# A change to a kernel

A Trainium2 kernel in raw Bass. Each change is traced through the code before it is run; then its result is given, and at the end why.

## The inputs

From the reference program:

~~~python
D_MODEL = 1024
BATCH = 1
SEQ = 256
DEPTH = 2
CHUNK = 64
HEAD_DIM = 64
N_Q_HEADS = 8
N_KV_HEADS = 2
ATTN_WIDTH = N_Q_HEADS * HEAD_DIM
KV_WIDTH = N_KV_HEADS * HEAD_DIM
WINDOW = 128
WINDOW_CHUNKS = WINDOW // CHUNK
ROPE_DIM = HEAD_DIM // 4
ROPE_THETA = 500000.0
CONV_WIDTH = D_MODEL // 2
CONV_KERNEL = 31
SSM_WIDTH = D_MODEL // 2
SSM_GROUP = 16
SSM_GROUPS = SSM_WIDTH // SSM_GROUP
SSM_STATE = 64
N_BRANCH = 3
D_FF = -(-8 * D_MODEL // (3 * 256)) * 256
EPS = 1e-6
DT_MIN = 1e-3
DT_MAX = 1e-1
NEG_INF = -1e30
OFF_K = ATTN_WIDTH
OFF_V = OFF_K + KV_WIDTH
OFF_CA = OFF_V + KV_WIDTH
OFF_CB = OFF_CA + CONV_WIDTH
OFF_SU = OFF_CB + CONV_WIDTH
OFF_G = OFF_SU + SSM_WIDTH
IN_WIDTH = OFF_G + N_BRANCH * D_MODEL
kernel_name = "hybrid_swa_conformer_s5_adaln_trunk"
~~~

The reference program's inputs, by name, type and shape:

~~~text
x: float32 [1, 256, 1024]
c: float32 [1, 1024]
positions: int32 [1, 256]
w_mod: float32 [2, 1024, 6144]
b_mod: float32 [2, 6144]
norm1_g: float32 [2, 1024]
w_in: float32 [2, 1024, 5376]
attn_sinks: float32 [2, 8]
w_attn_o: float32 [2, 512, 1024]
conv_dw_w: float32 [2, 31, 512]
conv_dw_b: float32 [2, 512]
conv_ln_g: float32 [2, 512]
conv_ln_b: float32 [2, 512]
conv_pw_w: float32 [2, 512, 1024]
ssm_a_re: float32 [2, 32, 64]
ssm_a_im: float32 [2, 32, 64]
ssm_log_dt: float32 [2, 32]
ssm_b_re: float32 [2, 32, 64, 16]
ssm_b_im: float32 [2, 32, 64, 16]
ssm_c_re: float32 [2, 32, 16, 64]
ssm_c_im: float32 [2, 32, 16, 64]
ssm_d: float32 [2, 512]
ssm_glu_a: float32 [2, 512, 1024]
ssm_glu_b: float32 [2, 512, 1024]
w_out: float32 [2, 1024, 1024]
norm2_g: float32 [2, 1024]
w_ffn_in: float32 [2, 1024, 5632]
w_ffn_out: float32 [2, 2816, 1024]
final_norm_g: float32 [1024]
~~~

## The kernel

This version passes the check below. Parts that the changes do not touch are left out, as marked.

~~~python
from contextlib import ExitStack
import numpy as np
import concourse.bass as bass
from concourse import mybir
ALU = mybir.AluOpType
ACT = mybir.ActivationFunctionType
F32 = mybir.dt.float32
F32R = mybir.dt.float32r
I32 = mybir.dt.int32
AX_X = mybir.AxisListType.X
P = 128
D = 1024
T = 256
DEPTH = 2
DK = D // P
# ... lines 16 to 27 left out
NC = T // STEPS
DFF = 2816
# ... lines 30 to 34 left out
OFF_K, OFF_V, OFF_CA, OFF_CB, OFF_SU, OFF_G = 512, 640, 768, 1280, 1792, 2304
BC = 256
# ... lines 37 to 44 left out
M_SH1, M_SC1, M_G1, M_SH2, M_SC2, M_G2 = 0, 8, 16, 24, 32, 40
# ... lines 46 to 56 left out
NAMES = block_names()
NB = len(NAMES)
AT = {name: i for i, name in enumerate(NAMES)}
PAIRED, SINGLE = ("gs", "ga", "gc", "wo"), ("gla", "glb", "ao", "cp")
TILES = T // P
def n_units(name):
    kind, n = name
    return TILES if kind in SINGLE or kind in PAIRED and n % 2 else 1
# ... lines 65 to 68 left out
def plan_banks():
    bank_of, before, owner = {}, {}, {}
    for l in range(DEPTH):
        owner[4] = owner[5] = ("y", l)
        turn = 0
        for i, (kind, n) in enumerate(NAMES):
            if i in (WIDE.start, WIDE.stop):
                turn = 0
# ... lines 77 to 107 left out
PREP_AT = AT[("fg", 1)]
# ... lines 109 to 118 left out
N_RAW, N_HI, N_LO = 4, 3, 2
AHEAD = 2
# ... lines 121 to 129 left out
        elif i in NEXT_MOD_AT:
# ... lines 131 to 142 left out
    count, slot_of, landed, after = [0] * N_RAW, {}, {}, {}
    owner = [None] * N_RAW
    for n, item in enumerate(items):
# ... lines 146 to 150 left out
ITEMS, SLOT, LANDED, AFTER = plan_loads()
# ... lines 152 to 158 left out
class Steps:
    def __init__(self, sem):
        self.sem, self.n = sem, 0
    def __call__(self, ins):
        self.n += 1
        ins.then_inc(self.sem, 1)
        return self.n
def trunk(nc, A, out):
    with ExitStack() as ctx:
        def sb(name, shape, dt=F32):
            return ctx.enter_context(nc.sbuf_tensor(name, shape, dt))
        def sem(name):
            return ctx.enter_context(nc.semaphore(name))
        bank = [ctx.enter_context(nc.psum_tensor(f"bank{n}", [P, 512], F32)) for n in range(8)]
# ... lines 173 to 176 left out
        raw = [sb(f"raw{n}", [P, 2048]) for n in range(N_RAW)]
        whi = [sb(f"whi{n}", [P, 2048], F32R) for n in range(N_HI)]
        wlo = [sb(f"wlo{n}", [P, 2048], F32R) for n in range(N_LO)]
        x = sb("x", [P, TILES, D])
        h = sb("h", [P, DK, T])
        hhi = sb("hhi", [P, DK, T], F32R)
        hlo = sb("hlo", [P, DK, T], F32R)
        gate = sb("gate", [P, DK, T])
        gates = gate[:, :, :].rearrange("p a b -> p (a b)").rearrange("p (t n) -> p t n", t=TILES)
        bhi = sb("bhi", [P, 4, T], F32R)
        blo = sb("blo", [P, 4, T], F32R)
# ... lines 188 to 193 left out
        prod = sb("prod", [P, 4, T])
        m = gate[:, 4:8, :]
        u_ssm = sb("u_ssm", [P, CT, T])
        ys = u_ssm
        g2 = u_ssm[:, :, :].rearrange("p a b -> p (a b)")
        uc = sb("uc", [P, CT, PAD + T])
        yc = sb("yc", [P, CT, T])
        qT = h[:, 0:4, :]
        kT = sb("kT", [P, T])
        vv = sb("vv", [P, 3, P])
        rtmp = m[:, 0:2, :]
        pr = h[:, 4:6, :].rearrange("p a b -> p (a b)").rearrange("p (t k) -> p t k", t=4)
        pT = h[:, 6:8, :].rearrange("p a b -> p (a b)").rearrange("p (t k) -> p t k", t=4)
# ... lines 207 to 212 stand in the diff
        iota = sb("iota", [P, NC + 8])
        ident = sb("ident", [P, P])
        ones = sb("ones", [P, P])
        rot = sb("rot", [P, P])
# ... lines 217 to 221 left out
        crow = sb("crow", [DK, P])
        vec = [sb(f"vec{l}", [P, VROWS]) for l in range(DEPTH)]
        ldv = [sb(f"ldv{l}", [P, ST]) for l in range(DEPTH)]
        tapv = [sb(f"tapv{l}", [P, CT, TAPS]) for l in range(DEPTH)]
        sink = sb("sink", [P, DEPTH, NQ])
        modv = sb("modv", [P, 48])
        scale1 = sb("scale1", [P, DK])
        scale2 = sb("scale2", [P, DK])
        cact = sb("cact", [P, DK])
        cact32 = sb("cact32", [P, DK, 32])
# ... lines 232 to 244 left out
        mix = blx[:, 0:2048].rearrange("p (t n) -> p t n", t=TILES)
# ... lines 246 to 248 left out
        ss = sb("ss", [P, 2 * TILES])
        rb = sb("rb", [P, TILES])
        rt = sb("rt", [P, TILES])
# ... lines 252 to 258 left out
        s_c, s_const, s_const2, s_x = sem("c_landed"), sem("const_landed"), sem("late_const_landed"), sem("x_landed")
        s_bc = [sem(f"bc_landed{l}") for l in range(DEPTH)]
        s_rows = [sem(f"rows_landed{l}") for l in range(DEPTH)]
        s_land = [sem(f"raw_landed{n}") for n in range(N_RAW)]
        s_hi, s_unit, s_modused = sem("hi_ready"), sem("unit_ready"), sem("mod_weights_used")
        s_lo = {"pool": sem("lo_ready_pool"), "dve": sem("lo_ready_dve")}
        s_dve, s_act = sem("dve_step"), sem("act_step")
        s_out = sem("out_stored")
        ldt_spread, vec_tr, vec_cp, c_tr, silu_c, c_ready = (
# ... lines 268 to 275 stand in the diff
            sem(n) for n in "u_ready z_ready z_used s_ready y_ready y_used ys_hi ys_lo".split())
        qk_ready, rot_ready, rope_ready, vt_ready, v_ready = (
            sem(n) for n in "qk_ready rot_ready rope_ready vt_ready v_ready".split())
        sc_ready, mx_ready, ex_ready, pr_ready, pt_ready, pt_copied, pv_ready, at_copied, at_hi, at_lo = (
            sem(n) for n in "sc_ready mx_ready ex_ready pr_ready pt_ready pt_copied pv_ready at_copied at_hi at_lo".split())
        sigb_ready, uc_ready, conv_ready, csum_ready, mean_ready, cent_ready, csq_ready, cvar_ready, cstd_ready, cnorm_ready, csilu_ready, c_hi, c_lo = (
            sem(n) for n in "sigb_ready uc_ready conv_ready csum_ready mean_ready cent_ready csq_ready cvar_ready cstd_ready cnorm_ready csilu_ready c_hi c_lo".split())
        gate_ready, ao_read, cp_read, glsig_ready, gl_read, gl_mixed = (
            sem(n) for n in "gate_ready ao_read cp_read glsig_ready gl_read gl_mixed".split())
        x_mid, x_next, silu_ready, act_ready, act_hi, act_lo, ffn_sum = (
            sem(n) for n in "x_mid x_next silu_ready act_ready act_hi act_lo ffn_sum".split())
        prep_exp, prep_ang, prep_sin, bc_src, bc_tr, bc_cp, ca_ready, kt_ready, kf_zero, kf_ready = (
            sem(n) for n in "prep_exp prep_ang prep_sin bc_src bc_tr bc_cp ca_ready kt_ready kf_zero kf_ready".split())
        pos_copied, rope_ang, rope_sin, tab_ang, tab_sin, tab_ready = (
            sem(n) for n in "pos_copied rope_ang rope_sin tab_ang tab_sin tab_ready".split())
        fin_ready, fin_act, fin_dve = (
            sem(n) for n in "fin_ready fin_act fin_dve".split())
        w_in, w_ffn_in = A["w_in"], A["w_ffn_in"]
        def by_k(w, l):
# ... lines 295 to 300 stand in the diff
        def small_vectors(eng, l):
            for r0, n, name in ((R_N1, 8, "norm1_g"), (R_N2, 8, "norm2_g"), (R_DWB, 4, "conv_dw_b"),
                                (R_LNG, 4, "conv_ln_g"), (R_LNB, 4, "conv_ln_b"), (R_D, 4, "ssm_d")):
                eng.dma_start(rows[r0:r0 + n, :], A[name][l].rearrange("(r c) -> r c", c=P)).then_inc(s_rows[l], 16)
# ... lines 305 to 313 left out
        def load_x(eng):
            for j in range(2):
                eng.dma_start(x[:, j, :], A["x"][0, j * P:(j + 1) * P, :]).then_inc(s_x, 16)
# ... lines 317 to 319 left out
        def late_constants(eng):
            eng.dma_start(ones[:, :], A["c_ones"]).then_inc(s_const2, 16)
            eng.dma_start(rot[:, :], A["c_rot"]).then_inc(s_const2, 16)
            eng.dma_start(iota[:, :], A["c_iota"]).then_inc(s_const2, 16)
            eng.dma_start(posi, A["positions"].to_broadcast([P, T])).then_inc(s_const2, 16)
            eng.dma_start(sink[:, :, :], A["attn_sinks"].rearrange("(o l) q -> o l q", o=1).to_broadcast([P, DEPTH, NQ])).then_inc(s_const2, 16)
        @block.sync
        def _(sp):
            sp.dma_start(crow[:, :], A["c"].rearrange("b (r c) -> (b r) c", c=P)).then_inc(s_c, 16)
            sp.dma_start(ident[:, :], A["c_ident"]).then_inc(s_const, 16)
            sp.dma_start(consts[:, :], A["c_small"]).then_inc(s_const, 16)
            def main(l, i, dst):
# ... lines 332 to 334 left out
                if kind in ("su", "ca", "cb", "kv"):
                    c0 = {"su": OFF_SU, "ca": OFF_CA, "cb": OFF_CB, "kv": OFF_K}[kind] + BC * n
                    return [(k8, by_k(w_in, l)[:, :, c0:c0 + BC])]
                if kind in PAIRED:
                    w, c0 = (A["w_out"], 0) if kind == "wo" else (w_in, OFF_G + {"ga": 0, "gc": D, "gs": 2 * D}[kind])
                    u, part = divmod(n, 2)
# ... lines 341 to 350 left out
                if kind in ("fg", "fu"):
                    c0 = n * BC + (DFF if kind == "fu" else 0)
                    return [(k8, by_k(w_ffn_in, l)[:, :, c0:c0 + BC])]
                return [(dst.rearrange("p (k n) -> p k n", k=2), by_k(A["w_ffn_out"], l)[:, 2 * n:2 * n + 2, :])]
            for item in ITEMS:
                if item == ITEMS[1]:
                    load_x(sp)
                was = AFTER.get(item)
                if was and was[0] == "main":
                    e = lo_engine(was[2])
                    sp.wait_ge(s_lo[e], LO_NO[(was[1], was[2])] + 1)
                elif was:
                    sp.wait_ge(s_modused, MOD_NO[was] + 1)
                dst, landed, _ = landed_in(item)
                if item[0] == "mod":
                    _, l, ng, k = item
                    if k == 4 and (l, ng) != (0, 0):
                        sp.wait_ge(mod_tr, 3 * l + ng)
                        if ng != 1:
                            sp.wait_ge(g_tr, 4 * l + (2 if ng == 2 else 0))
# ... lines 371 to 377 stand in the diff
                        sp.dma_start(d, src).then_inc(landed, 16)
                    if item[1] == 0 and DEPTH > 1 and item[2] == AT[("fg", 0)]:
                        sp.wait_ge(c_lo, 1)
                        b_and_c(sp, 1)
                    if item[1:] == (DEPTH - 1, AT[("fg", 0)]):
                        sp.wait_ge(s_ready, 2 * DEPTH)
                        sp.dma_start(final_g, A["final_norm_g"].rearrange("(o n) -> o n", o=1).to_broadcast([P, D])).then_inc(s_final_g, 16)
            for n in range(4):
                j, c = divmod(n, 2)
# ... lines 387 to 390 left out
        def _(pe):
            mm = nc.tensor.matmul
            def hi_lo(o, w_hi, w_lo, a_hi, a_lo, start, stop):
                mm(o, w_hi, a_hi, start=start, stop=False, skip_group_check=True)
                mm(o, w_hi, a_lo, start=False, stop=False, skip_group_check=True)
                return mm(o, w_lo, a_hi, start=False, stop=stop, skip_group_check=True)
            def unit_bank(l, i, n=0):
# ... lines 398 to 414 left out
                return bank[BANK_OF[(l, i, n)]]
            def mod_block(l, ng, k):
                item = ("mod", l, ng, k)
                weights, landed, value = landed_in(item)
                pe.wait_ge(landed, value)
                if MOD_NO[item] == 0:
                    pe.wait_ge(c_ready, 1)
                elif k == 0:
                    pe.wait_ge(mod_ready, MOD_NO[item] // DK)
                for q in range(4):
                    last = mm(b_mod[32 * q:32 * q + 32, :], cact32[:, k, :], weights[:, q * 512:(q + 1) * 512],
                              start=(k == 0), stop=(k == DK - 1), skip_group_check=True)
                last.then_inc(s_modused, 1)
            def mod_columns(n):
                pe.wait_ge(mod_row, n + 1)
                for j in range(4):
                    last = mm(b_mod[:, 4 * j:4 * j + 4], modrow[:, j * P:(j + 1) * P], consts[:, 0:4], start=(j == 0), stop=(j == 3), skip_group_check=True)
                last.then_inc(mod_tr, 1)
            def g_rows(l, ng, half):
                pe.wait_ge(mod_row, 3 * l + ng + 1)
                if ng == 1 and half == 0:
                    pe.wait_ge(v_ready, l + 1)
                else:
# ... lines 438 to 454 stand in the diff
                    pe.wait_ge(hlo_ready, H_PER_LAYER * l + H0["wo"] + g - 1)
                n, t = divmod(g, TILES)
                for k in range(4):
                    last = nc.tensor.transpose((b_s, b_t)[g % 2][:, k * P:(k + 1) * P], mix[:, t, (4 * n + k) * P:(4 * n + k + 1) * P], ident[:, :])
                last.then_inc(mixt_ready, 1)
            def ssm_in(l):
                pe.wait_ge(u_ready, 2 * l + 2)
                pe.wait_ge(bc_cp, ROUNDS * (l + 1))
                if l == 0:
                    pe.wait_ge(kf_ready, 1)
                for k in range(CT):
                    for a in range(2):
                        for j in range(STEPS):
                            for q in range(4):
                                r = slice(32 * q, 32 * q + 32)
                                o = b_z[q][:, (2 * k + a) * NC:(2 * k + a + 1) * NC]
                                last = mm(o, bl[r, a, STEPS - 1 - j, k, :], u_ssm[r, k, j * NC:(j + 1) * NC],
                                          start=(k == 0 and a == 0 and j == 0), stop=(j == STEPS - 1), skip_group_check=True)
                last.then_inc(z_ready, 1)
            def ssm_within(l):
                pe.wait_ge(kf_ready, l + 1)
# ... lines 476 to 480 left out
            def ssm_out(l, half):
                pe.wait_ge(s_ready, 2 * l + half + 1)
                s = state[half].rearrange("p a (q c n) -> p a q c n", q=2, c=CT)
                for k in range(CT):
                    for j in range(STEPS):
                        c0 = (k % 2) * T + j * NC
# ... lines 487 to 586 left out
            def main_block(l, i, middle):
                kind, n = NAMES[i]
                mi = l * NB + i
                W, V = whi[mi % N_HI], wlo[mi % N_LO]
                pe.wait_ge(s_lo[lo_engine(i)], LO_NO[(l, i)] + 1)
                w8 = [w[:, :].rearrange("p (k n) -> p k n", k=DK) for w in (W, V)]
                w4 = [w[:, :].rearrange("p (k n) -> p k n", k=4) for w in (W, V)]
                if n == 0 and kind in ("su", "fg"):
                    o = unit_bank(l, i)
                    for k in range(DK):
                        done = H_PER_LAYER * l + H0[kind] + k + 1
                        pe.wait_ge(hlo_ready, done)
# ... lines 599 to 613 left out
                elif kind in PAIRED:
                    part = n % 2
                    for t in range(TILES):
                        o = bank[BANK_OF[(l, i - 1, t)]] if part else unit_bank(l, i, t)
                        tok = slice(t * P, (t + 1) * P)
                        if kind == "wo" and n < 2:
                            pe.wait_ge(hlo_ready, H_PER_LAYER * l + H0["wo"] + 2 * part + t + 1)
# ... lines 621 to 629 left out
                elif kind == "fo":
                    w2 = [w[:, :].rearrange("p (k n) -> p k n", k=2) for w in (W, V)]
                    pe.wait_ge(act_lo, l * NF + n + 1)
                    for t in range(TILES):
                        tok = slice(t * P, (t + 1) * P)
                        for half in range(2):
                            cols = slice(half * 512, (half + 1) * 512)
                            for k in range(2):
                                a = (n % 2) * 2 + k
                                last = hi_lo(bank[4 + 2 * t + half][:, :], bhi[:, a, tok], blo[:, a, tok], w2[0][:, k, cols], w2[1][:, k, cols],
                                             n == 0 and k == 0, n == NF - 1 and k == 1)
                            if n == NF - 1 and (t, half) != (TILES - 1, 1):
# ... lines 642 to 645 left out
                else:
                    o = unit_bank(l, i)
                    for c in range(2):
                        for k in range(DK):
                            st = [w[:, k, c * P:(c + 1) * P] for w in w8]
                            last = hi_lo(o[:, c * T:(c + 1) * T], st[0], st[1], hhi[:, k, :], hlo[:, k, :], k == 0, k == DK - 1)
                        if c == 0:
                            middle()
                    last.then_inc(s_unit, 1)
            def small_columns(l):
                pe.wait_ge(s_rows[l], 16 * N_ROWS)
# ... lines 657 to 662 stand in the diff
                    last = nc.tensor.transpose(b_y[:, 256 + c * 32:256 + c * 32 + TAPS], taps[:, c * P:(c + 1) * P], ident[0:TAPS, 0:TAPS])
                last.then_inc(vec_tr, 1)
            def side(l, t):
                if t == ROPE_Q_AT:
# ... lines 667 to 688 left out
                if l + 1 < DEPTH and t in ROUND_AT[l + 1]:
                    for n in ROUND_AT[l + 1][t]:
                        prep_round(l + 1, n)
                if l + 1 < DEPTH and t == TAPS_AT[l + 1]:
# ... lines 693 to 698 left out
                    conv_stat(l, int(t == CONV_VAR_AT))
            pe.wait_ge(s_const, 32)
            pe.wait_ge(s_c, 16)
            nc.tensor.transpose(b_mod[:, 0:DK], crow[:, :], ident[0:DK, 0:DK]).then_inc(c_tr, 1)
# ... lines 703 to 720 stand in the diff
                        mod_columns(n)
                    if NAMES[i] in (("su", 0), ("fg", 0)):
                        behind_norm(l, i)
                    else:
                        for m3 in mods_at(l, i):
                            mod_block(*m3)
# ... lines 727 to 732 stand in the diff
            late_constants(pool)
            pool.wait_ge(s_modused, 5)
            b_and_c(pool, 0)
            nc.gpsimd.memset(kf[:, :, :, :], 0.0).then_inc(kf_zero, 1)
            for l in range(DEPTH):
                for i in range(NB):
                    if lo_engine(i) != "pool":
                        continue
                    mi = l * NB + i
                    pool.wait_ge(s_hi, mi + 1)
                    if mi >= N_LO:
                        pool.wait_ge(s_unit, used(mi - N_LO))
                    nc.gpsimd.tensor_tensor(wlo[mi % N_LO][:, :], raw[SLOT[("main", l, i)]][:, :], whi[mi % N_HI][:, :].bitcast(F32),
                                            ALU.subtract).then_inc(s_lo["pool"], 1)
        @block.scalar
        def _(act):
# ... lines 749 to 752 left out
            def hi(mi):
                if mi >= DEPTH * NB:
                    return
                item = ("main", *divmod(mi, NB))
                act.wait_ge(s_land[SLOT[item]], LANDED[item])
                if mi >= N_HI:
                    act.wait_ge(s_unit, used(mi - N_HI))
                fn(whi[mi % N_HI][:, :], raw[SLOT[item]][:, :], ACT.Copy).then_inc(s_hi, 1)
            def unit(l, i, n=0):
                act.wait_ge(s_unit, l * UNITS + UNIT0[i] + n + 1)
                return bank[BANK_OF[(l, i, n)]][:, :]
            def square(n, t, half):
                if n == 0:
                    act.wait_ge(s_x, 32)
                elif n % 2:
                    act.wait_ge(x_mid, 4 * (n // 2) + 2 * half + t + 1)
                else:
                    act.wait_ge(x_next, 4 * (n // 2 - 1) + 2 * t + half + 1)
                c = 2 * t + half
                fn(h[:, 2 * c:2 * c + 2, :], x[:, t, half * 512:(half + 1) * 512].rearrange("p (a b) -> p a b", a=2), ACT.Square,
                   accum_out=ss[:, c:c + 1]).then_inc(sq_ready, 1)
            def root(n, t):
                act.wait_ge(rb_ready, TILES * n + t + 1)
# ... lines 776 to 784 stand in the diff
                fn(hhi[:, 4 * n:4 * n + 4, t * P:(t + 1) * P], (b_s, b_t)[g % 2][:, :].rearrange("p (k q) -> p k q", k=4), ACT.Copy).then_inc(hhi_ready, 1)
            def g_copy(l, ng, half):
                act.wait_ge(g_tr, 4 * l + 2 * (ng - 1) + half + 1)
                dst = g1 if ng == 1 else g2
                act.wait_ge(s_ready, 2 * l + 2)
                act.wait_ge(ys_lo, l + 1)
                fn(dst[:, half * 512:(half + 1) * 512], b_y[:, :], ACT.Copy).then_inc(g_ready, 1)
# ... lines 792 to 798 left out
            def round_copy(l, n):
                act.wait_ge(bc_tr, ROUNDS * l + n + 1)
                src = round_bank(l, n)[:, :]
                if n < B_ROUNDS:
                    a, t = divmod(n, STEPS)
                    fn(bl[:, a, t], src.rearrange("p (c n) -> p c n", c=CT), ACT.Copy).then_inc(bc_cp, 1)
                else:
                    a = n - B_ROUNDS
                    fn(ct[:, a], src.rearrange("p (s o) -> p s o", s=ST), ACT.Copy, scale=(1.0, -1.0)[a]).then_inc(bc_cp, 1)
            def taps_copy(l):
# ... lines 809 to 813 left out
                last.then_inc(kf_ready, 1)
            def table(l):
# ... lines 816 to 822 left out
                fn(cos, cos, ACT.Identity, scale=-2.0, bias=ones[:, 0:1]).then_inc(tab_ready, 1)
# ... lines 824 to 831 left out
            def probs_copy(l, r):
                act.wait_ge(pt_ready, 4 * l + r + 1)
                fn(pT[:, :, :], b_t[:, :].rearrange("p (t q) -> p t q", t=4), ACT.Copy).then_inc(pt_copied, 1)
            def att_copy(l, r):
# ... lines 836 to 838 left out
                fn(att[p, :, j * P:(j + 1) * P], b_t[p, :].rearrange("p (t q) -> p t q", t=4), ACT.Copy).then_inc(at_copied, 1)
            def att_hi(l):
                act.wait_ge(at_copied, 4 * (l + 1))
                act.wait_ge(s_unit, used(l * NB + AT[("gla", 1)]))
                fn(bhi[:, :, :], att, ACT.Copy).then_inc(at_hi, 1)
            def conv_mean(l):
                act.wait_ge(csum_ready, l + 1)
                fn(mean[:, :], b_t[:, 0:T], ACT.Copy, scale=1.0 / CW).then_inc(mean_ready, 1)
                act.wait_ge(cent_ready, l + 1)
                fn(uc[:, :, 0:T], yc[:, :, :], ACT.Square).then_inc(csq_ready, 1)
            def conv_silu(l):
                act.wait_ge(cvar_ready, l + 1)
                fn(mean[:, :], b_t[:, T:2 * T], ACT.Sqrt, bias=consts[:, 7:8], scale=1.0 / CW).then_inc(cstd_ready, 1)
# ... lines 852 to 856 left out
                act.wait_ge(s_unit, used(l * NB + AT[("ao", 1)]))
                fn(bhi[:, :, :], yc[:, :, :], ACT.Copy).then_inc(c_hi, 1)
            def ssm_hi(l):
                act.wait_ge(y_used, l + 1)
                fn(bhi[:, :, :].rearrange("p k (n j) -> p k n j", j=STEPS), ys[:, :, :].rearrange("p k (j n) -> p k n j", j=STEPS),
                   ACT.Copy).then_inc(ys_hi, 1)
            def post(l, i):
                kind, n = NAMES[i]
                two = slice(2 * n, 2 * n + 2)
                if kind == "su":
                    fn(u_ssm[:, two, :].rearrange("p k (j n) -> p k n j", j=STEPS), unit(l, i).rearrange("p (k n j) -> p k n j", k=2, j=STEPS),
                       ACT.Copy).then_inc(u_ready, 1)
                elif kind == "q":
                    fn(qT[:, two, :], halves(unit(l, i)), ACT.Copy).then_inc(qk_ready, 1)
                elif kind == "kv":
                    b = unit(l, i)
                    fn(kT[:, :], b[:, 0:T], ACT.Copy)
                    fn(vT[:, :], b[:, T:2 * T], ACT.Copy).then_inc(qk_ready, 1)
# ... lines 875 to 878 left out
                elif kind in ("ga", "gc", "gs"):
# ... lines 880 to 882 left out
                    for t in range(TILES):
# ... lines 884 to 889 left out
                        fn(gates[:, t, u * 512:(u + 1) * 512], bank[BANK_OF[(l, i - 1, t)]][:, :], ACT.Sigmoid).then_inc(gate_ready, 1)
                elif kind == "glb":
                    for t in range(TILES):
# ... lines 893 to 896 left out
                elif kind == "fg":
# ... lines 898 to 900 left out
                    a = 2 * (n % 2)
                    fn(gate[:, a:a + 2, :], halves(b), ACT.Silu).then_inc(silu_ready, 1)
                elif kind == "wo":
# ... lines 904 to 909 stand in the diff
                        act.wait_ge(s_unit, used(l * NB + AT[("fo", n - 2)]))
                    a = 2 * (n % 2)
                    fn(bhi[:, a:a + 2, :], gate[:, a:a + 2, :], ACT.Copy).then_inc(act_hi, 1)
            def side(l, t):
# ... lines 914 to 938 left out
                if l + 1 < DEPTH and t in ROUND_AT[l + 1]:
                    for n in ROUND_AT[l + 1][t]:
                        round_copy(l + 1, n)
                if l + 1 < DEPTH and t == TABLE_AT[l + 1]:
                    table(l + 1)
                if l + 1 < DEPTH and t == TAPS_AT[l + 1]:
# ... lines 945 to 949 left out
            fn(cact[:, :], b_mod[:, 0:DK], ACT.Silu).then_inc(silu_c, 1)
            for t in range(TILES):
                for half in range(2):
# ... lines 953 to 958 stand in the diff
            hi(1)
            norm_hi(0, 4, DK)
            for l in range(DEPTH):
                for i in range(NB):
# ... lines 963 to 975 stand in the diff
                            prep(l + 1)
                    if (l, i) == (0, 2):
                        act.wait_ge(rope_ang, 1)
                        fn(sinr[:, :], tmp[:, 0, :], ACT.Sin)
# ... lines 980 to 992 stand in the diff
                fn(gates[:, t, 0:512], gates[:, t, 0:512], ACT.Copy, scale=rt[:, t:t + 1]).then_inc(fin_act, 1)
        @block.vector
        def _(dve):
# ... lines 996 to 1001 left out
            def rows4(ap, n):
                return ap.rearrange("p (o t) -> p o t", o=1).to_broadcast([P, n, T])
            def halves(ap):
# ... lines 1005 to 1018 stand in the diff
            def reduce_angle(dst, src, k):
                then(V.tensor_scalar(k, src, 1.0 / TWO_PI, ROUND, ALU.mult, ALU.add))
                then(V.tensor_scalar(k, k, ROUND, None, ALU.subtract))
                then(V.scalar_tensor_tensor(out=dst, in0=k, scalar=-C1, in1=src, op0=ALU.mult, op1=ALU.add))
                then(V.scalar_tensor_tensor(out=dst, in0=k, scalar=-C2, in1=dst, op0=ALU.mult, op1=ALU.add))
                then(V.scalar_tensor_tensor(out=dst, in0=k, scalar=-C3, in1=dst, op0=ALU.mult, op1=ALU.add))
                return V.tensor_scalar(dst, dst, PI_LOW, -PI_LOW, ALU.min, ALU.max)
            EARLY = ("ao", "cp", "gla", "wo")
            dt, th, dr, turn, ang, turns, nre, d1, d2, fre, fim, t1, t2 = (small[:, n, :] for n in range(13))
# ... lines 1028 to 1033 left out
            def discretize(l):
# ... lines 1035 to 1039 left out
                then(reduce_angle(ang, th, turn))
# ... lines 1041 to 1045 left out
                tt(pw[:, 1], pw[:, 1], pw[:, 5], ALU.subtract).then_inc(prep_ang, 1)
# ... lines 1047 to 1119 left out
            def table(l):
# ... lines 1121 to 1125 left out
                tt(a, a, k, ALU.subtract).then_inc(tab_ang, 1)
# ... lines 1127 to 1130 left out
            def mod_vectors(l, ng):
                n = 3 * l + ng
                dve.wait_ge(mod_tr, n + 1)
                c0 = 16 * ng
                V.tensor_copy(modv[:, c0:c0 + 16].rearrange("p (q j) -> p j q", q=4), b_mod[:, 0:16].rearrange("p (j q) -> p j q", q=4)).then_inc(mod_ready, 1)
                dve.wait_ge(mod_ready, n + 1)
                if ng != 1:
                    s, m0, r0 = (scale1, M_SC1, R_N1) if ng == 0 else (scale2, M_SC2, R_N2)
                    V.scalar_tensor_tensor(out=s[:, :], in0=modv[:, m0:m0 + DK], scalar=1.0, in1=vec[l][:, r0:r0 + DK], op0=ALU.add,
                                           op1=ALU.mult).then_inc(scale_ready, 1)
                    dve.wait_ge(scale_ready, 2 * l + (ng == 2) + 1)
            def mod_bias(n):
                dve.wait_ge(s_bias, 16 * (n + 1))
                dve.wait_ge(s_modused, DK * (n + 1))
                tt(modrow[:, :], b_mod[:, :], modrow[:, :], ALU.add).then_inc(mod_row, 1)
            def part_sum(n, t):
                dve.wait_ge(sq_ready, 4 * n + (t if n % 2 else 2 * t) + 1)
                V.tensor_scalar(rb[:, t:t + 1], ss[:, 2 * t:2 * t + 1], 1.0 / D, EPS, ALU.mult, ALU.add).then_inc(rb_ready, 1)
            def root(n, t):
                dve.wait_ge(rms_ready, TILES * n + t + 1)
                last = V.reciprocal(rt[:, t:t + 1], rt[:, t:t + 1])
                if n < 2 * DEPTH:
                    then(last)
                    last = V.tensor_scalar(rinv[:, t * P:(t + 1) * P], ident[:, :], rt[:, t:t + 1], None, ALU.mult)
# ... lines 1155 to 1169 stand in the diff
                tok = slice(t * P, (t + 1) * P)
                tt(hlo[:, 4 * n:4 * n + 4, tok], (b_s, b_t)[g % 2][:, :].rearrange("p (k q) -> p k q", k=4),
                   hhi[:, 4 * n:4 * n + 4, tok].bitcast(F32), ALU.subtract).then_inc(hlo_ready, 1)
            def rope(l, c):
# ... lines 1174 to 1176 left out
                q = qT[:, 2 * c:2 * c + 2, :] if c < 2 else kT[:, :].rearrange("p (o t) -> p o t", o=1)
                step(V.tensor_tensor(rtmp[:, 0:w, :], src, rows4(sinr[:, :], w), ALU.mult))
                then(V.tensor_tensor(q, q, rows4(cosr[:, :], w), ALU.mult))
                V.tensor_tensor(q, q, rtmp[:, 0:w, :], ALU.add).then_inc(rope_ready, 1)
# ... lines 1181 to 1184 left out
            def softmax_max(l, r):
                n = 4 * l + r
                j, g = divmod(r, 2)
# ... lines 1188 to 1201 left out
            def att_lo(l):
                dve.wait_ge(at_hi, l + 1)
                V.tensor_tensor(blo[:, :, :], att, bhi[:, :, :].bitcast(F32), ALU.subtract).then_inc(at_lo, 1)
            def ssm(l, half):
# ... lines 1206 to 1235 left out
                tt(s[:, 1], s2[:, 0], c2[:, 1], ALU.add).then_inc(s_ready, 1)
# ... lines 1237 to 1255 left out
            def conv_center(l):
                dve.wait_ge(mean_ready, l + 1)
                V.tensor_tensor(yc[:, :, :], yc[:, :, :], rows4(mean[:, :], 4), ALU.subtract).then_inc(cent_ready, 1)
            def conv_norm(l):
# ... lines 1260 to 1263 left out
                V.tensor_tensor(blo[:, :, :], yc[:, :, :], bhi[:, :, :].bitcast(F32), ALU.subtract).then_inc(c_lo, 1)
            def ssm_lo(l):
                dve.wait_ge(ys_hi, l + 1)
                in_time = "p k (n j) -> p k n j"
                tt(blo[:, :, :].rearrange(in_time, j=STEPS), ys[:, :, :].rearrange("p k (j n) -> p k n j", j=STEPS),
                   bhi[:, :, :].bitcast(F32).rearrange(in_time, j=STEPS), ALU.subtract).then_inc(ys_lo, 1)
            def post(l, i, parts=(0, 1)):
                kind, n = NAMES[i]
                if kind == "ca":
                    b = unit(l, i)
                    dve.wait_ge(sigb_ready, 2 * l + n + 1)
                    V.tensor_tensor(uc[:, 2 * n:2 * n + 2, PAD:PAD + T], halves(b), tmp[:, :, :], ALU.mult).then_inc(uc_ready, 1)
                    dve.wait_ge(uc_ready, 2 * l + n + 1)
                elif kind in ("ao", "cp", "gla"):
                    for t in parts:
# ... lines 1279 to 1293 left out
                        else:
                            tt(flat(tmp), b, gates[:, t, cols], ALU.mult).then_inc(cp_read, 1)
                            dve.wait_ge(cp_read, v)
                            tt(mix[:, t, cols], mix[:, t, cols], flat(tmp), ALU.add).then_inc(mixed, 1)
                            dve.wait_ge(mixed, v)
                elif kind == "wo":
# ... lines 1300 to 1303 left out
                    for t in parts:
                        v = 4 * l + 2 * u + t + 1
                        dve.wait_ge(s_unit, l * UNITS + UNIT0[i] + t + 1)
                        if t == 0 and u == 0:
                            dve.wait_ge(g_ready, 4 * l + 2)
                        tt(flat(tmp), bank[BANK_OF[(l, i - 1, t)]][:, :], g1[:, cols], ALU.mult).then_inc(wo_read, 1)
                        dve.wait_ge(wo_read, v)
                        tt(x[:, t, cols], x[:, t, cols], flat(tmp), ALU.add).then_inc(x_mid, 1)
                        dve.wait_ge(x_mid, v)
                        if u == 0:
                            part_sum(2 * l + 1, t)
                elif kind == "fu":
# ... lines 1316 to 1321 left out
                    V.tensor_tensor(blo[:, a, :], gate[:, a, :], bhi[:, a, :].bitcast(F32), ALU.subtract).then_inc(act_lo, 1)
                elif kind == "fo" and n == NF - 1:
                    dve.wait_ge(g_ready, 4 * l + 4)
                    for t in range(TILES):
                        for half in range(2):
                            c = 2 * t + half
                            v = 4 * l + c + 1
                            cols = slice(half * 512, (half + 1) * 512)
                            if c < 3:
                                dve.wait_ge(ffn_sum, 3 * l + c + 1)
                            else:
                                dve.wait_ge(s_unit, used(l * NB + i))
                            tt(flat(tmp), bank[4 + c][:, :], g2[:, cols], ALU.mult).then_inc(fo_read, 1)
                            dve.wait_ge(fo_read, v)
                            tt(x[:, t, cols], x[:, t, cols], flat(tmp), ALU.add).then_inc(x_next, 1)
                            dve.wait_ge(x_next, v)
                            if half == 0:
                                part_sum(2 * l + 2, t)
                            if l == DEPTH - 1:
# ... lines 1341 to 1350 stand in the diff
                V.tensor_copy(tapv[l][:, :, :], b_y[:, 256:384].rearrange("p (c k) -> p c k", c=CT)[:, :, 0:TAPS]).then_inc(vec_cp, 1)
            def side(l, t):
                if t == ROPE_Q_AT:
# ... lines 1354 to 1381 left out
                if l + 1 < DEPTH and t == TABLE_AT[l + 1]:
                    table(l + 1)
                for a in range(2):
                    if l + 1 < DEPTH and t == POWERS_AT[l + 1][a]:
                        c_powers(l + 1, a)
                if l + 1 < DEPTH and t == DECAY_AT[l + 1]:
# ... lines 1388 to 1397 left out
            V.tensor_copy(cact32[:, :, :], bcast(cact[:, :], 32)).then_inc(c_ready, 1)
            for t in range(TILES):
                part_sum(0, t)
# ... lines 1401 to 1406 stand in the diff
            discretize(0)
            b_factor(0)
            lo(0)
            mod_bias(0)
            mod_vectors(0, 0)
            norm(0, "su", 0, scale1, M_SH1)
            lo(1)
            b_source(0, 0)
            for l in range(DEPTH):
                for i in range(NB):
                    for n in mod_ends_at(l, i - 2):
                        mod_vectors(*divmod(n, 3))
# ... lines 1419 to 1421 left out
                    if NAMES[i][0] in EARLY:
                        post(l, i, (0,))
                    side(l, 2 * i + 1)
                    if (l, i) == (0, 2):
# ... lines 1426 to 1430 left out
                        then(V.tensor_scalar(cosr[:, :], cosr[:, :], -2.0, 1.0, ALU.mult, ALU.add))
                    if l + 1 < DEPTH:
                        if i == PREP_AT - 1:
                            small_vectors_in(l + 1)
                        if i == PREP_AT:
                            discretize(l + 1)
                        if i == PREP_AT + 1:
                            b_factor(l + 1)
                        if i in B_AT[l + 1]:
# ... lines 1440 to 1459 stand in the diff
                V.tensor_scalar(gates[:, t, 512:1024], gates[:, t, 512:1024], rt[:, t:t + 1], None, ALU.mult).then_inc(fin_dve, 1)
_INS = ("x", "c", "positions", "w_mod", "b_mod", "norm1_g", "w_in", "attn_sinks", "w_attn_o", "conv_dw_w", "conv_dw_b",
        "conv_ln_g", "conv_ln_b", "conv_pw_w", "ssm_a_re", "ssm_a_im", "ssm_log_dt", "ssm_b_re", "ssm_b_im", "ssm_c_re",
# ... lines 1463 to 1469 left out
    half = ROPE_DIM // 2
# ... lines 1471 to 1483 left out
def kernel(**inputs):
# ... lines 1485 to 1488 left out
    A = {n: nc.dram_tensor(f"in_{n}", a.shape, mybir.dt.from_np(a.dtype), kind="ExternalInput").ap() for n, a in arrays.items()}
# ... lines 1490 to 1493 left out
~~~

## The check

Each version is built for the chip and then run in the instruction-level simulator with its race detector on. The run must end, and the outputs must be finite and agree with the reference within bounds. A version can fail by a data race, a semaphore race, a deadlock, NaN or inf, wrong values, a read of memory that it has not written, or a refusal by the build. The simulator fills memory that was never written with NaN and refuses most reads of bytes that still belong to an earlier tile.

## Change 1, to the kernel above

~~~diff
--- before.py
+++ after.py
@@ -207,6 +207,7 @@
         tmp = sb("tmp", [P, 2, T])
         rinv = sb("rinv", [P, T])
         vT = mean = rinv
+        rinv_rows = kT
         modrow = sb("modrow", [P, 512])
         cosr = sb("cosr", [P, T])
         sinr = sb("sinr", [P, T])
@@ -268,8 +269,8 @@
             sem(n) for n in "ldt_spread vec_tr vec_cp c_tr silu_c c_ready".split())
         row_zero, s_bias, mod_row, mod_tr, mod_ready, scale_ready, g_tr, g_ready = (
             sem(n) for n in "row_zero bias_landed mod_row mod_tr mod_ready scale_ready g_tr g_ready".split())
-        sq_ready, rb_ready, rms_ready, diag_ready, xt_ready, h_full, hhi_ready, hlo_ready = (
-            sem(n) for n in "sq_ready rb_ready rms_ready diag_ready xt_ready h_full hhi_ready hlo_ready".split())
+        sq_ready, rb_ready, rms_ready, diag_ready, xt_ready, rinv_spread, rinv_copied, h_full, hhi_ready, hlo_ready = (
+            sem(n) for n in "sq_ready rb_ready rms_ready diag_ready xt_ready rinv_spread rinv_copied h_full hhi_ready hlo_ready".split())
         mixed, mixt_ready, wo_read, fo_read, s_final_g = (
             sem(n) for n in "mixed mixt_ready wo_read fo_read final_g_landed".split())
         u_ready, z_ready, z_used, s_ready, y_ready, y_used, ys_hi, ys_lo = (
@@ -295,6 +296,11 @@
             return w[l].rearrange("(k p) n -> p k n", p=P)
         def landed_in(item):
             return raw[SLOT[item]][:, :], s_land[SLOT[item]], LANDED[item]
+        def turned_x(n, k):
+            b = (1, 3, 4, 5) if n and n % 2 == 0 else (4, 5, 6, 7)
+            return bank[b[k // 2]][:, (k % 2) * T:(k % 2 + 1) * T]
+        def rinv_bank(n):
+            return bank[1 if n == 0 else 3 if n % 2 else 6]
         def round_bank(l, n):
             return b_y if l else (b_s, b_t)[n % 2]
         block = ctx.enter_context(nc.Block())
@@ -371,7 +377,7 @@
                         load_bias(sp, l, ng)
                     sp.dma_start(dst, A["w_mod"][l, k * P:(k + 1) * P, ng * MODC:(ng + 1) * MODC]).then_inc(landed, 16)
                 else:
-                    if item[1:] == (0, PREP_AT) and DEPTH > 1:
+                    if item[1:] == (0, AT[("gc", 3)]) and DEPTH > 1:
                         sp.wait_ge(gl_read, 4)
                         small_vectors(sp, 1)
                     for d, src in main(item[1], item[2], dst):
@@ -438,17 +444,24 @@
                     pe.wait_ge(g_ready, 4 * l + 2 * (ng - 1) + half)
                 r = 32 * (2 * (ng - 1) + half)
                 mm(b_y[:, :], ones[r:r + 1, :], modrow[r:r + 1, :], start=True, stop=True, skip_group_check=True).then_inc(g_tr, 1)
-            def turn(n):
-                for t in range(TILES):
-                    pe.wait_ge(diag_ready, TILES * n + t + 1)
-                    if t == 0 and n and n % 2 == 0:
-                        pe.wait_ge(fo_read, 2 * n)
-                    for k in range(DK):
-                        c0 = (k % 2) * T + t * P
-                        last = mm(bank[4 + k // 2][:, c0:c0 + P], x[:, t, k * P:(k + 1) * P], rinv[:, t * P:(t + 1) * P],
-                                  start=True, stop=True, skip_group_check=True)
-                        if t == TILES - 1:
-                            last.then_inc(xt_ready, 1)
+            def turn_part(n, t, half):
+                if n == 0:
+                    pe.wait_ge(s_x, 32)
+                elif n % 2:
+                    pe.wait_ge(x_mid, 4 * (n // 2) + 2 * half + t + 1)
+                else:
+                    pe.wait_ge(x_next, 4 * (n // 2 - 1) + 2 * t + half + 1)
+                    if t == 0 and half == 0:
+                        pe.wait_ge(kf_ready, n // 2 + 1)
+                for k in range(4 * half, 4 * half + 4):
+                    last = nc.tensor.transpose(turned_x(n, k)[:, t * P:(t + 1) * P], x[:, t, k * P:(k + 1) * P], ident[:, :])
+                last.then_inc(xt_ready, 1)
+            def spread_rinv(n, t):
+                pe.wait_ge(diag_ready, TILES * n + t + 1)
+                if n % 2:
+                    pe.wait_ge(g_ready, 4 * (n // 2) + 4)
+                mm(rinv_bank(n)[:, t * P:(t + 1) * P], ones[:, :], rinv[:, t * P:(t + 1) * P], start=True, stop=True,
+                   skip_group_check=True).then_inc(rinv_spread, 1)
             def mix_turn(l, g):
                 pe.wait_ge(mixed, 4 * l + g + 1)
                 if g >= 2:
@@ -657,6 +670,7 @@
                 pe.wait_ge(ldt_spread, l + 1)
                 if l:
                     pe.wait_ge(g_ready, 4 * l)
+                    pe.wait_ge(rinv_copied, 2 * l)
                 nc.tensor.transpose(b_y[:, 0:VROWS], rows, ident[0:VROWS, 0:VROWS])
                 nc.tensor.transpose(b_y[:, P:P + ST], ldtr, ident[0:ST, 0:ST])
                 for c in range(CT):
@@ -703,18 +717,34 @@
             for k in range(DK):
                 mod_block(0, 0, k)
                 if k == 4:
-                    turn(0)
+                    pe.wait_ge(s_const2, 16 * 5)
+                    for t in range(TILES):
+                        for half in range(2):
+                            turn_part(0, t, half)
+                    for t in range(TILES):
+                        spread_rinv(0, t)
                 if k == 5:
                     small_columns(0)
-            pe.wait_ge(s_const2, 16 * 5)
             mod_columns(0)
             def behind_norm(l, i):
                 n = 2 * l + (NAMES[i][0] == "fg")
                 mods = mods_at(l, i)
-                if n:
+                if n % 2:
+                    turn_part(n, 0, 1)
                     for m3 in mods:
                         mod_block(*m3)
-                    turn(n)
+                    spread_rinv(n, 0)
+                    turn_part(n, 1, 1)
+                    spread_rinv(n, 1)
+                elif n:
+                    turn_part(n, 0, 0)
+                    turn_part(n, 0, 1)
+                    for m3 in mods:
+                        mod_block(*m3)
+                    turn_part(n, 1, 0)
+                    spread_rinv(n, 0)
+                    turn_part(n, 1, 1)
+                    spread_rinv(n, 1)
             for l in range(DEPTH):
                 for i in range(NB):
                     for n in mod_ends_at(l, i - 2):
@@ -727,6 +757,9 @@
                     side(l, 2 * i)
                     if i == PREP_AT - 1 and l + 1 < DEPTH:
                         small_columns(l + 1)
+                    if NAMES[i] == ("wo", 3):
+                        for t in range(TILES):
+                            turn_part(2 * l + 1, t, 0)
                     main_block(l, i, lambda: side(l, 2 * i + 1))
         @block.gpsimd
         def _(pool):
@@ -776,9 +809,13 @@
                 act.wait_ge(sq_ready, 4 * n + 3 + t if n % 2 else 4 * n + 2 * t + 2)
                 fn(rt[:, t:t + 1], ss[:, 2 * t + 1:2 * t + 2], ACT.Sqrt, bias=rb[:, t:t + 1], scale=1.0 / D).then_inc(rms_ready, 1)
             def norm_hi(n, k0, k1):
+                shift = M_SH2 if n % 2 else M_SH1
                 for k in range(k0, k1):
                     act.wait_ge(h_full, DK * n + k + 1)
-                    fn(hhi[:, k, :], h[:, k, :], ACT.Copy).then_inc(hhi_ready, 1)
+                    fn(hhi[:, k, :], h[:, k, :], ACT.Identity, bias=modv[:, shift + k:shift + k + 1]).then_inc(hhi_ready, 1)
+            def rinv_copy(n):
+                act.wait_ge(rinv_spread, TILES * (n + 1))
+                fn(rinv_rows[:, :], rinv_bank(n)[:, 0:T], ACT.Copy).then_inc(rinv_copied, 1)
             def mix_hi(l, g):
                 n, t = divmod(g, TILES)
                 act.wait_ge(mixt_ready, 4 * l + g + 1)
@@ -904,6 +941,8 @@
                     if n % 2:
                         for t in range(TILES):
                             square(2 * l + 1, t, n // 2)
+                            if n == 3:
+                                root(2 * l + 1, t)
                 elif kind == "fu":
                     act.wait_ge(act_ready, l * NF + n + 1)
                     if n >= 2:
@@ -953,6 +992,7 @@
                     square(0, t, half)
             for t in range(TILES):
                 root(0, t)
+            rinv_copy(0)
             prep(0)
             hi(0)
             norm_hi(0, 0, 4)
@@ -963,13 +1003,12 @@
                     side(l, 2 * i)
                     if i in BEFORE_NORM:
                         fn(unused[:, :], consts[:, 7:8], ACT.Sqrt)
+                    hi(l * NB + i + AHEAD)
                     if i == NB - 1:
                         for t in range(TILES):
                             for half in range(2):
                                 square(2 * l + 2, t, half)
                             root(2 * l + 2, t)
-                    else:
-                        hi(l * NB + i + AHEAD)
                     side(l, 2 * i + 1)
                     if l + 1 < DEPTH:
                         if i == PREP_AT:
@@ -980,13 +1019,11 @@
                         fn(cosr[:, :], tmp[:, 0, :], ACT.Sin, scale=0.5).then_inc(rope_sin, 1)
                     post(l, i)
                     if NAMES[i] == ("wo", 3):
-                        for t in range(TILES):
-                            root(2 * l + 1, t)
+                        rinv_copy(2 * l + 1)
                         norm_hi(2 * l + 1, 0, DK)
                 if l + 1 < DEPTH:
-                    norm_hi(2 * l + 2, 0, DK // 2)
-                    hi((l + 1) * NB + AHEAD - 1)
-                    norm_hi(2 * l + 2, DK // 2, DK)
+                    rinv_copy(2 * l + 2)
+                    norm_hi(2 * l + 2, 0, DK)
             for t in range(TILES):
                 act.wait_ge(diag_ready, TILES * 2 * DEPTH + t + 1)
                 act.wait_ge(fin_ready, 2 * t + 1)
@@ -1005,14 +1042,17 @@
                 return ap.rearrange("p (c t) -> p c t", c=2)
             def flat(ap):
                 return ap[:, :, :].rearrange("p a b -> p (a b)")
-            def lo(mi):
+            def lo(mi, half=None):
                 if mi >= DEPTH * NB or lo_engine(mi % NB) != "dve":
                     return
                 dve.wait_ge(s_hi, mi + 1)
                 if mi >= N_LO:
                     dve.wait_ge(s_unit, used(mi - N_LO))
-                V.tensor_tensor(wlo[mi % N_LO][:, :], raw[SLOT[("main", *divmod(mi, NB))]][:, :], whi[mi % N_HI][:, :].bitcast(F32),
-                                ALU.subtract).then_inc(s_lo["dve"], 1)
+                n = slice(0, 2048) if half is None else slice(1024 * half, 1024 * half + 1024)
+                part = V.tensor_tensor(wlo[mi % N_LO][:, n], raw[SLOT[("main", *divmod(mi, NB))]][:, n], whi[mi % N_HI][:, n].bitcast(F32),
+                                       ALU.subtract)
+                if half != 0:
+                    part.then_inc(s_lo["dve"], 1)
             def unit(l, i, n=0):
                 dve.wait_ge(s_unit, l * UNITS + UNIT0[i] + n + 1)
                 return bank[BANK_OF[(l, i, n)]][:, :]
@@ -1155,15 +1195,17 @@
                 last.then_inc(diag_ready, 1)
             def norm(l, kind, n, s, shift):
                 h0 = H_PER_LAYER * l + H0[kind]
+                dve.wait_ge(xt_ready, 4 * n + 4)
+                dve.wait_ge(rinv_copied, n + 1)
                 for k in range(DK + 2):
                     if k < DK:
-                        dve.wait_ge(xt_ready, DK * n + (k | 1) + 1)
-                        V.tensor_scalar(h[:, k, :], bank[4 + k // 2][:, (k % 2) * T:(k % 2 + 1) * T], s[:, k:k + 1], modv[:, shift + k:shift + k + 1],
-                                        ALU.mult, ALU.add).then_inc(h_full, 1)
+                        V.scalar_tensor_tensor(out=h[:, k, :], in0=turned_x(n, k), scalar=s[:, k:k + 1], in1=rinv_rows[:, :],
+                                               op0=ALU.mult, op1=ALU.mult).then_inc(h_full, 1)
                     if k >= 2:
                         j = k - 2
                         dve.wait_ge(hhi_ready, h0 + j + 1)
-                        tt(hlo[:, j, :], h[:, j, :], hhi[:, j, :].bitcast(F32), ALU.subtract).then_inc(hlo_ready, 1)
+                        V.scalar_tensor_tensor(out=hlo[:, j, :], in0=h[:, j, :], scalar=modv[:, shift + j:shift + j + 1],
+                                               in1=hhi[:, j, :].bitcast(F32), op0=ALU.add, op1=ALU.subtract).then_inc(hlo_ready, 1)
             def mix_lo(l, g):
                 n, t = divmod(g, TILES)
                 dve.wait_ge(hhi_ready, H_PER_LAYER * l + H0["wo"] + g + 1)
@@ -1341,10 +1383,14 @@
                                 if c == 0:
                                     dve.wait_ge(s_final_g, 16)
                                 tt(gates[:, t, cols], x[:, t, cols], final_g[:, cols], ALU.mult).then_inc(fin_ready, 1)
+                        if t == TILES - 1:
+                            lo(l * NB + i + AHEAD, 0)
                         root(2 * l + 2, t)
-            def small_vectors_in(l):
+                    lo(l * NB + i + AHEAD, 1)
+            def spread_ldt(l):
                 dve.wait_ge(s_rows[l], 16 * N_ROWS)
                 V.tensor_copy(ldtr.rearrange("s (g n) -> s g n", g=2), bcast(ldt[:, :], HEAD)).then_inc(ldt_spread, 1)
+            def small_vectors_in(l):
                 dve.wait_ge(vec_tr, l + 1)
                 V.tensor_copy(vec[l][:, :], b_y[:, 0:VROWS])
                 V.tensor_copy(ldv[l][:, :], b_y[:, P:P + ST])
@@ -1401,6 +1447,7 @@
             dve.wait_ge(s_const, 32)
             for t in range(TILES):
                 root(0, t)
+            spread_ldt(0)
             small_vectors_in(0)
             dve.wait_ge(s_const2, 16 * 5)
             then(V.tensor_copy(tmp[:, 1, :], posi))
@@ -1440,20 +1487,24 @@
                             b_source(l + 1, B_AT[l + 1][i][0])
                         if i == C_AT[l + 1]:
                             c_source(l + 1)
-                    if i < NB - 1:
+                    if l + 1 < DEPTH and NAMES[i] == ("wo", 2):
+                        spread_ldt(l + 1)
+                    if i < NB - 1 and NAMES[i] != ("wo", 3):
                         lo(l * NB + i + AHEAD)
                     if (l, i) == (0, 0):
                         b_source(0, 1)
                     if (l, i) == (0, 1):
                         c_source(0)
+                    if NAMES[i] == ("wo", 3):
+                        root(2 * l + 1, 0)
                     post(l, i, (1,) if NAMES[i][0] in EARLY else (0, 1))
                     if NAMES[i] == ("wo", 3):
-                        for t in range(TILES):
-                            root(2 * l + 1, t)
+                        lo(l * NB + i + AHEAD, 0)
+                        root(2 * l + 1, 1)
+                        lo(l * NB + i + AHEAD, 1)
                         norm(l, "fg", 2 * l + 1, scale2, M_SH2)
                 if l + 1 < DEPTH:
                     norm(l + 1, "su", 2 * l + 2, scale1, M_SH1)
-                    lo((l + 1) * NB + 1)
             for t in range(TILES):
                 dve.wait_ge(diag_ready, TILES * 2 * DEPTH + t + 1)
                 dve.wait_ge(fin_ready, 2 * t + 2)
~~~

### Trace

1. The hunks, in order.
- Alias `rinv_rows = kT`, [P,256] F32. New semaphores `rinv_spread`, `rinv_copied`.
- `turned_x` uses banks 4-7 for n=0 and odd n, banks 1,3,4,5 for even n>0. `rinv_bank` is 1 (n=0), 3 (odd), 6 (even).
- The SP load of the layer-1 small vectors moves from item `PREP_AT` to `gc 3`.
- PE: `turn` becomes `turn_part` (plain transposes) plus `spread_rinv` (ones matmul). `small_columns` gains a `rinv_copied` wait. The prologue, `behind_norm` and `wo 3` call them.
- ACT: `norm_hi` adds a bias; `rinv_copy` is new; `root` moves into the wo post; `hi` moves before the last squares.
- DVE: `lo` may be halved; `norm` uses two `scalar_tensor_tensor` forms; `spread_ldt` is split off; `root` and `lo` are reordered.

2. Is the arithmetic the same? Before, `x` times diag(rinv) gave x·r, then `s*..+shift`. Now `h = xT * s * r`, with `rinv_rows` from `ones.T @ diag`. That product gives out[m,n] = r[n] on every partition, which matches tokens along the free axis. `hhi = h + shift` through `ACT.Identity`, and `hlo = (h + shift) - hhi`. Both halves sum to the same value. `shift` is M_SH1 for even n and M_SH2 for odd n on both engines. Values agree.

3. Are the operands legal? The first form reads one PSUM tensor and one SBUF tensor, so the Trainium skill's limit of one PSUM tensor input on VectorE (PSUM page) is kept. Every SBUF operand starts at partition 0, so no quadrant mismatch arises. The transposes are F32 [128,128] into 128 columns of a bank. `spread_rinv` writes 128 columns; its second `start=True` clears bits but not data, as the PSUM page states, and nothing accumulates there.

4. Counts. `xt_ready` rises 4 per n (2 tiles × 2 halves); `norm` waits `4*n+4`, so 4, 8, 12, 16. `rinv_spread` rises 2 per n; `rinv_copy` waits `TILES*(n+1)` = 2, 4, 6, 8. `rinv_copied` rises 1 per n; `norm` waits n+1. `small_columns(1)` waits 2, which is n=1's copy. All reachable values match.

5. Prologue: can it lock? At k=4 PE waits `s_const2` 80: five DMAs issued by `late_constants(pool)` before Pool's own `s_modused` wait, and `mod_block(0,0,4)` has already issued. `turn_part(0,..)` waits `s_x` 32. `spread_rinv(0,t)` waits `diag_ready`, which DVE's `root(0,t)` gives before `spread_ldt(0)`. ACT does `root(0,t)` and then `rinv_copy(0)`. k=5 waits `ldt_spread` 1, after the roots. No cycle.

6. Odd n, l=0, n=1. Before `wo 3`, PE waits `x_mid` 1 and 2, both from the `wo 1` post. Those do not need wo 3. After it, `turn_part(1,0,1)` waits `x_mid` 3, from `post(l,i,(0,))` at wo 3. ACT's `square(1,0,1)` raises `sq_ready` to 4+3=7, exactly `root`'s `4*n+3+t`. DVE's `root(1,0)` stands after the part-0 post and before part 1; its `rms_ready` 3 comes from ACT after that square. Closed, and tile 1 follows with 8 and `x_mid` 4.

7. Do banks 4-7 still hold wo sums then? `turn_part(1,t,0)` writes banks 4 and 5 while the `wo 2` sums are open. `BANK_OF` comes from `plan_banks`, whose body is left out, so the wo banks cannot be read. The same limit applies to `turn_part(1,0,1)` on 6 and 7 before `x_mid` 4. This place stays open.

8. `spread_rinv(1,t)` writes bank 3 after `g_ready` 4. ACT must issue the `g_copy` for ng=2 before `rinv_copy(1)`, or PE and ACT lock. The call sites are in left-out lines. `norm(l,"fg")` needs `scale2` from ng 2, so that row exists before the norm; this suggests, without proving, that its copies come early.

9. Even n, n=2. `turn_part(2,0,0)` waits `x_next` 1 and `kf_ready` 2, then writes banks 1 and 3. `turn_part(2,0,1)` waits `x_next` 2, so banks 4 and 5 have been read (`fo_read` precedes each x add on DVE). `turn_part(2,1,0)` waits 3, so bank 6 has been read, and only then does `spread_rinv(2,0)` write bank 6. `turn_part(2,1,1)` waits 4. The bank choice follows the reads exactly. FFN units were read before `act_lo`, which the last fo waits for, so bank 1 is free if it was one of those.

10. Could `hi` before the last squares lock? DVE's `part_sum(2,0)` needs ACT's square, and `x_next` 2 comes after it. `hi(NB+1)` waits a landed load and `used(NB-2)`, finished by PE earlier. The raw slot is freed by a main item about four back, unless a mod block of `mods_at(1, su 0)` holds it. The halved `lo(NB+1)` waits the same `s_hi` and `used(NB-1)`; only half 1 increments, after half 0 on the same queue with DVE finishing in order. At the last layer it returns.

11. `kT` as row buffer. `rinv_copy(1)` writes after attention is long consumed, through the at/hlo chain. `rinv_copy(2)` follows ACT's `h_full` 16 waits, after DVE's reads. The next `kT` write is the kv post, after a unit that needed every `hlo_ready`, so DVE's reads are done. Whether `posi` shares these bytes stands in left-out lines.

12. `modv` read by ACT: `h_full` is issued after DVE's `mod_ready` wait, and DVE waits `hhi_ready` before any rewrite. `rinv` rewrite: DVE held `rinv_copied`, after PE's read. Ordered.

13. Small vectors: the SP still waits `gl_read` 4. The `gla`/`glb` posts stand ahead of `ao` by the `bhi` waits, and `gc` feeds `cp`, so the load at `gc 3` likely has its wait met. `spread_ldt(1)` at wo 2 precedes PE's `ldt_spread` 2 wait. What `rows` and `ldtr` alias is left out.

14. Weighing: every printed count, order and operand closes. Open are the wo banks against 4-7, the `g_copy` position, and the aliases of `rows`, `ldtr` and `posi`. The riskiest new access is the transpose into banks 1,3,4,5 beside the fo reads, closed by `pe.wait_ge(x_next, 4 * (n // 2 - 1) + 2 * t + half + 1)`. The forecast is a pass, with a PSUM or alias race as the main alternative.

Verdict before the run: it passes the check (chance of passing: 66 in 100).

### Result

The version passed the check. It also gave the right result on a Trainium2 chip.

## Why change 1 passed

A near version failed with a data race:

~~~text
PsumBankConflict: PSUM bank conflict (core 0): Activation READ(bank1) and the earlier PE WRITE(bank1) both use PSUM bank 1, partitions 0-31, and nothing orders them: the earlier instruction is PE instruction #39 and engine Activation is only synchronized with PE instructions through #38.
Prior Instruction I-524 :  PE Matmult wait:S[diag_ready]>=2 out=[dt.float32@bank1_set+128:[[512, 128], [1, 128]]] in=[dt.float32@rinv_set+128:[[256, 128], [1, 128]], dt.float32@ones_set:[[128, 128], [1, 128]]] start_tensor_calc=True stop_tensor_calc=True tile_size=(128, 128) tile_position=(0, 0)  update:S[rinv_spread]++1
[cut]
~~~

From that version to this one:

~~~diff
--- before.py
+++ after.py
@@ -671,5 +671,5 @@
                 if l:
                     pe.wait_ge(g_ready, 4 * l)
-                    pe.wait_ge(rinv_copied, TILES * 2 * l)
+                    pe.wait_ge(rinv_copied, 2 * l)
                 nc.tensor.transpose(b_y[:, 0:VROWS], rows, ident[0:VROWS, 0:VROWS])
                 nc.tensor.transpose(b_y[:, P:P + ST], ldtr, ident[0:ST, 0:ST])
@@ -815,7 +815,6 @@
                     fn(hhi[:, k, :], h[:, k, :], ACT.Identity, bias=modv[:, shift + k:shift + k + 1]).then_inc(hhi_ready, 1)
             def rinv_copy(n):
-                for t in range(TILES):
-                    act.wait_ge(rinv_spread, TILES * n + t + 1)
-                    fn(rinv_rows[:, t * P:(t + 1) * P], rinv_bank(n)[:, t * P:(t + 1) * P], ACT.Copy).then_inc(rinv_copied, 1)
+                act.wait_ge(rinv_spread, TILES * (n + 1))
+                fn(rinv_rows[:, :], rinv_bank(n)[:, 0:T], ACT.Copy).then_inc(rinv_copied, 1)
             def mix_hi(l, g):
                 n, t = divmod(g, TILES)
@@ -1198,5 +1197,5 @@
                 h0 = H_PER_LAYER * l + H0[kind]
                 dve.wait_ge(xt_ready, 4 * n + 4)
-                dve.wait_ge(rinv_copied, TILES * (n + 1))
+                dve.wait_ge(rinv_copied, n + 1)
                 for k in range(DK + 2):
                     if k < DK:
~~~

The place that the near version broke is the bank that both `spread_rinv` matmuls share. For `n == 0`, `rinv_bank` gives bank 1; tile 0 fills columns 0-127 and tile 1 columns 128-255. PE issues the two back to back, each with its own `rinv_spread` increment.

The passing `rinv_copy` first executes `act.wait_ge(rinv_spread, TILES * (n + 1))`, which is 2 for n=0, so ACT reads only when both writes are complete. DVE then waits `rinv_copied` at `n + 1`.

The near version waited `TILES * n + t + 1`, so 1 for the first copy, and read columns 0-127 while the tile 1 matmul could still be writing. The message names that matmul: `bank1_set+128`, `wait:S[diag_ready]>=2`, PE #39, with ACT synchronized only through #38. The ACT instruction is not identified; it is likely the copy for t=0.

The columns are disjoint, but the rule, from the message and the PSUM skill page, goes by bank and 32-partition quadrant. The page also gives such a pairing as `PSUM_COLLISION` on trn2; the near version on a chip was not run. For n = 1, 2 and 3 the printed code gives the per-tile copy the same gap; the message shows only n = 0.

The trace in hindsight. The forecast was right. Step 4 decided the point without seeing it: it counted "`rinv_copy` waits `TILES*(n+1)` = 2, 4, 6, 8", which is correct, but never said that this wait keeps ACT off a bank PE still writes. Step 14 ranked the transposes into banks 1,3,4,5 as riskiest instead.

Steps 7, 8, 11 and 13 left `BANK_OF`, the `g_copy` call sites and the aliases of `posi`, `rows` and `ldtr` open; the pass settles these for the checker. Step 10 guessed the raw slot, and step 9 which FFN units use bank 1.

To carry over. When several matmuls fill column ranges of one PSUM bank and another engine copies them out, check that its first read waits for the last write into that bank and quadrant, not only for the write of its own columns, or that each later write there waits for that read.
